# A change to a kernel

A Trainium2 kernel in raw Bass. Each change is traced through the code before it is run; then its result is given, and at the end why.

## The inputs

From the reference program:

~~~python
D_MODEL = 1024
BATCH = 1
SEQ = 512
DEPTH = 2
QBLK = 128
NORM_EPS = 1e-6
ROPE_BASE = 10000.0
MAX_POS_OFFSET = 4096
A_HEADS = 8
A_HEAD_DIM = 64
IDX_HEADS = 4
IDX_DIM = 64
DSA_TOPK = 256
A_WIDTH = A_HEADS * A_HEAD_DIM
B_HEADS = 4
B_QK_DIM = 64
B_V_DIM = 128
RET_CHUNK = 128
B_WIDTH = B_HEADS * B_V_DIM
C_HEADS = 4
C_QK_DIM = 64
C_V_DIM = 128
C_WIDTH = C_HEADS * C_V_DIM
D_HEADS = 8
D_NOPE_DIM = 64
D_ROPE_DIM = 32
D_V_DIM = 64
D_Q_LORA = 256
D_KV_LORA = 128
D_WIDTH = D_HEADS * D_V_DIM
EVEN_MIX_WIDTH = A_WIDTH + B_WIDTH
ODD_MIX_WIDTH = C_WIDTH + D_WIDTH
EVEN_WIDTHS = (A_WIDTH, A_WIDTH, A_WIDTH, A_WIDTH,
               IDX_HEADS * IDX_DIM, IDX_DIM, IDX_HEADS,
               B_HEADS * B_QK_DIM, B_HEADS * B_QK_DIM,
               B_WIDTH, B_WIDTH)
ODD_WIDTHS = (C_HEADS * 2 * C_QK_DIM, C_HEADS * 2 * C_QK_DIM,
              C_WIDTH, C_WIDTH,
              D_Q_LORA, D_KV_LORA, D_ROPE_DIM, D_WIDTH)
EVEN_IN = sum(EVEN_WIDTHS)
DEPTH_2 = 1
def setup_inputs(seed=0):
    out = dict(first_inputs(seed))
    for name, value in second_inputs(seed + 1).items():
        if name != "x":
            out[name + "_2"] = value
    return out
def setup_inputs(seed=0):
    import zlib
    import numpy as np
    out = dict(_drawn_inputs(seed))
    spreads = {}
    factors = {'diff_subln': 24.474,
     'mla_q_norm': 8.0,
     'mla_kv_norm': 8.0,
     'ffn1_norm_2': 4.303,
     'mix_norm_2': 2.78,
     'hgrn_lb_logits_2': 5.255,
     'hgrn_out_norm_2': 6.952,
     'gdn_out_norm_2': 5.898,
     'ffn2_norm_2': 4.919}
    for name, (base, spread) in spreads.items():
        noise = np.random.default_rng([zlib.crc32(name.encode()), seed]).standard_normal(out[name].shape)
        drawn = base * np.exp(spread * noise) if base else spread * noise
        out[name] = __import__('jax').numpy.asarray(drawn.astype(out[name].dtype))
    for name, factor in factors.items():
        out[name] = (out[name] * factor).astype(out[name].dtype)
    return out
~~~

## The kernel

This version passes the check below. Parts that the changes do not touch are left out, as marked.

~~~python
from contextlib import ExitStack
import numpy as np
import concourse.bass as bass
from concourse import mybir
F32 = mybir.dt.float32
I32 = mybir.dt.int32
ALU = mybir.AluOpType
ACT = mybir.ActivationFunctionType
AX = mybir.AxisListType
P = 128
T = 512
NT = T // P
# ... lines 13 to 26 left out
B_H, B_K, B_V = 4, 64, 128
EV = dict(aq=0, ak=512, av=1024, ag=1536, iq=2048, ik=2304, iw=2368, bq=2372, bk=2628, bv=2884, bg=3396)
C_H, C_K, C_V = 4, 64, 128
M_H, M_N, M_R, M_V = 8, 64, 32, 64
M_QL, M_KL = 256, 128
M_Q = M_N + M_R
# ... lines 33 to 47 left out
def constants():
# ... lines 49 to 64 left out
    gam = 1.0 - 2.0 ** (-5.0 - np.arange(B_H))
# ... lines 66 to 147 left out
class Program:
    def __init__(self, nc, ctx, A, out, stages):
# ... lines 150 to 161 left out
        self.row = sb("norm_row", [P, D])
# ... lines 163 to 168 left out
        sem = lambda name: ctx.enter_context(nc.semaphore(name))
        self.sem = sem
# ... lines 171 to 199 left out
        self.steps = {"dve": sem("dve_step"), "act": sem("act_step"), }
        self.step_n = {"dve": 0, "act": 0}
# ... lines 202 to 232 left out
        self.probs_ready = sem("probs_ready")
        self.queries_rotated = sem("queries_rotated")
# ... lines 235 to 240 stand in the diff
        self.softplus_exp = sem("softplus_exp")
        self.softplus_in = sem("softplus_in")
# ... lines 243 to 248 left out
        self.cum_scaled = sem("cum_scaled")
        self.decays_beta = sem("decays_beta")
        self.decays_used = sem("decays_used")
        self.products_ready = sem("products_ready")
# ... lines 253 to 286 left out
    def const(self, name, n=None):
        a, b = self.const_at[name]
        return self.consts[:, a:b]
# ... lines 290 to 303 left out
        bank = among[at % len(among)]
# ... lines 305 to 307 left out
    def bank(self, key):
        return self.psum[:, self.jobs[key][0], :]
    def turn(self, key):
        return self.jobs[key][1]
    def full_of(self, key):
        return self.bank_full[self.jobs[key][0]]
    def free_of(self, key):
        return self.bank_free[self.jobs[key][0]]
    def one_more(self, who):
        self.step_n[who] += 1
        return self.steps[who]
# ... lines 319 to 327 left out
def pe_transpose(K, pe, key, src, n_cols=P):
    bank = K.next_bank(key)
# ... lines 330 to 334 left out
def pe_token_major(K, pe, key, act, n_cols, k0=0, nk=KD, col=0, blk=None, started=False, tiles=range(NT)):
    slot = K.ring[:, blk % SLOTS]
    for t in tiles:
        bank = K.next_bank((key, t))
# ... lines 339 to 346 left out
def pe_feature_major(K, pe, key, act, cols, blk, started=False):
    slot = K.ring[:, blk % SLOTS]
    for n, c in enumerate(cols):
        bank = K.next_bank((key, n))
# ... lines 351 to 357 left out
def pe_square(K, pe, key, act, after=None):
# ... lines 359 to 362 left out
def pe_square_half(K, pe, key, act, blk, half, k0, nk, after=None):
    slot = K.ring[:, blk % SLOTS]
    for t in range(NT):
        bank = pe_fresh(K, pe, (key, half, t))
# ... lines 367 to 374 left out
    K.banks_in_turn = LOW_BANKS
# ... lines 376 to 379 left out
        bank = pe_fresh(K, pe, (key, 0, t))
# ... lines 381 to 384 left out
    K.banks_in_turn = HIGH_BANKS
# ... lines 386 to 393 left out
    K.banks_in_turn = ALL_BANKS
# ... lines 395 to 399 left out
def pair(ap):
    return ap.rearrange("p (q t) -> p q t", q=2)
def quarters(K, blk, nk, inner=None):
# ... lines 403 to 420 left out
def pe_seven(K, pe, key, blk, nk, act, weights, tokens, token_major, inner=None, late_sums=False):
# ... lines 422 to 431 left out
        bank = pe_fresh(K, pe, (key, name))
# ... lines 433 to 447 left out
def dve_weight_sums(K, dve, blk, nk, weights, used, inner=None):
# ... lines 449 to 459 left out
def dve_token_sums(K, dve, act, nk, tokens, but_last=False, used=None):
# ... lines 461 to 477 left out
def dve_product(K, dve, key, name, out, other, op=ALU.add, scale=None, keep=False):
    key = (key, name)
    bank = K.bank(key)
    if len(out.shape) == 3:
        bank = pair(bank)
    dve.wait_ge(K.full_of(key), K.turn(key))
    if scale is None:
        ins = dve.tensor_tensor(out, other, bank, op)
    else:
        ins = dve.scalar_tensor_tensor(out, bank, scale, other, ALU.mult, ALU.add)
# ... lines 488 to 496 left out
def dve_seven_added(K, dve, key, quarter, copied, base, scale, between=None, finish=None):
# ... lines 498 to 520 left out
def dve_seven_fresh(K, dve, key, quarter, base, between=None):
# ... lines 522 to 532 left out
def mean_square(K, t, half=None):
# ... lines 534 to 537 left out
    elif s in ("ffn1", "ffn2"):
# ... lines 539 to 542 left out
def pe_next_norm(K, pe, s, same_banks=False):
    rows = scaled_rows(K, s)
    def turn(t):
        K.norm_n["pe"] += 1
        pe.wait_ge(K.rows_scaled, K.norm_n["pe"])
        for half in range(2):
            key = (s, "next", t, half)
            bank = K.next_bank(key, (K.jobs[((s, "out"), half, t)][0],) if same_banks else None)
            if K.turn(key) > 1:
                pe.wait_ge(K.free_of(key), K.turn(key) - 1)
            for c in range(4):
                kt = 4 * half + c
                last = pe.transpose(bank[:, c * P:(c + 1) * P], rows[:, t, kt * P:(kt + 1) * P], K.const("ident"))
            last.then_inc(K.full_of(key), 1)
    def after(t):
# ... lines 558 to 571 left out
def act_deviation(K, act, at, t, shifted):
    act.wait_ge(K.means_shifted, shifted)
    act.activation(K.stat[:, at + 12 + t:at + 13 + t], K.stat[:, at + 2 * t + 1:at + 2 * t + 2], ACT.Sqrt,
                   bias=K.stat[:, at + 8 + t:at + 9 + t]).then_inc(K.deviations, 1)
# ... lines 576 to 579 left out
        ins = act.activation(K.h_t[:, c, t * P:(t + 1) * P], K.bank(key)[:, c * P:(c + 1) * P], ACT.Copy,
                             scale=K.gains[:, gain + c:gain + c + 1])
# ... lines 582 to 669 left out
def pe_setup(K, pe, s):
# ... lines 671 to 673 left out
    bank = K.next_bank("gains")
    n = GAIN_COUNT
    pe.transpose(bank[:, 0:n], stage[0:n, 0, :], K.const("ident")[0:n, 0:n]).then_inc(K.full_of("gains"), 1)
    after = pe_next_norm(K, pe, "setup")
# ... lines 678 to 681 left out
def act_setup(K, act, s):
# ... lines 683 to 689 left out
    for t in range(NT):
# ... lines 691 to 694 left out
        act.activation(K.stat[:, 140 + t:141 + t], mean_square(K, t, 1), ACT.Sqrt,
                       bias=K.eps[:, 0:1]).then_inc(K.deviations, 1)
# ... lines 697 to 759 left out
        ins = dve.tensor_scalar(red[:, n, :], red[:, n, :], -3.1415925, None, ALU.max)
# ... lines 761 to 781 left out
    V = {}
# ... lines 783 to 794 left out
    V = ffn_views(K)
# ... lines 796 to 814 left out
    V = ffn_views(K)
# ... lines 816 to 825 left out
    before = ((s, FFN_BLOCKS - 1), "p2")
# ... lines 827 to 831 left out
        before = ((s, "out", n), "p2")
# ... lines 833 to 870 left out
    V = ffn_views(K)
# ... lines 872 to 931 left out
def over(ap, n, axis=1):
    shape = list(ap.shape)
    shape.insert(axis, n)
    return ap.unsqueeze(axis).to_broadcast(shape)
def attention_buffers(K, at):
    masked, at = K.carve(at, 2, T)
# ... lines 938 to 940 left out
def pe_attention(K, pe, tag, steps, bufs, beside=None, together=1):
# ... lines 942 to 974 left out
def act_attention(K, act, tag, steps, bufs, beside=None, ahead=None):
    masked, probs, probs_t = bufs
    n_steps, base = len(steps), K.att_base[tag]
    for n in range(n_steps + 1):
        if ahead:
            ahead(n)
        if n < n_steps:
# ... lines 982 to 985 left out
            act.activation(probs[:, n % 2, 0:nk], masked[:, n % 2, 0:nk], ACT.Exp,
                                  bias=K.stat[:, 20 + n % 4:21 + n % 4], scale=steps[n]["scale"],
# ... lines 988 to 998 left out
def dve_attention(K, dve, tag, steps, bufs, beside=None, together=1):
    masked, _, _ = bufs
# ... lines 1001 to 1004 left out
        bank = K.bank((tag, "s", n))
# ... lines 1006 to 1018 left out
        bank = K.bank((tag, "o", i))
# ... lines 1020 to 1092 left out
    V, e = {}, 0
# ... lines 1094 to 1096 left out
        V[name], e = K.carve(e, *shape)
# ... lines 1098 to 1103 left out
        V[name], e = K.carve(e, *shape)
# ... lines 1105 to 1116 left out
def even_steps(K, V):
    steps = []
    for ct in range(A_H // 2):
        for i, par in ((i, par) for i in range(NT) for par in range(2)):
            h, p, nk = 2 * ct + par, 64 * par, (i + 1) * P
            steps.append(dict(q=V["aq_t"][p:p + 64, ct, i * P:nk], k=V["ak_t"][p:p + 64, ct, 0:nk],
                              v=lambda kb, h=h: V["av"][:, kb, h * 64:(h + 1) * 64],
                              bias=V["select"][:, i - 1, 0:nk] if i else K.const("causal")[:, T - nk:T],
# ... lines 1125 to 1133 left out
        bank = K.next_bank(key, HIGH_BANKS)
# ... lines 1135 to 1139 left out
    V = even_views(K)
    K.banks_in_turn = LOW_BANKS
# ... lines 1142 to 1144 left out
    bank = pe_fresh(K, pe, (s, "ik"))
# ... lines 1146 to 1152 left out
    bank = pe_fresh(K, pe, (s, "ik2"))
    pe.matmul(bank[64:128, :], K.const("ident")[0:64, 0:64], V["ik_t"][0:64, 0, :], start=True,
              stop=True).then_inc(K.full_of((s, "ik2")), 1)
    bank = pe_fresh(K, pe, (s, "iw"))
# ... lines 1157 to 1178 left out
    K.banks_in_turn = LOW_BANKS
# ... lines 1180 to 1184 left out
        K.banks_in_turn = SIDE_BANKS
# ... lines 1186 to 1204 left out
        K.banks_in_turn = LOW_BANKS
    pe_attention(K, pe, "a", even_steps(K, V), V["att"], beside, 2)
    K.banks_in_turn = ALL_BANKS
# ... lines 1208 to 1218 left out
    bank = pe_fresh(K, pe, (s, "u", t))
# ... lines 1220 to 1251 left out
    V = even_views(K)
# ... lines 1253 to 1317 left out
        act.activation(even_quarter(V, EVEN_STREAMS[b], 1, 0), pair(K.bank(key)), ACT.Copy, scale=-1.0).then_inc(K.free_of(key), 1)
# ... lines 1319 to 1371 left out
    V = even_views(K)
# ... lines 1373 to 1446 left out
        ins = dve.tensor_tensor(m, m, V["bg"][:, t, :], ALU.mult)
# ... lines 1448 to 1458 left out
    ins = dve.tensor_tensor(V["kz"][:, t, :].rearrange("p (h c) -> p h c", h=B_H),
                            k.rearrange("p (h c) -> p h c", h=B_H), over(K.const("zeta"), 64, 2), ALU.mult)
# ... lines 1461 to 1463 left out
    bank = K.bank((s, "u", t))
# ... lines 1465 to 1500 left out
    V, e = {}, 0
# ... lines 1502 to 1505 left out
        V[name], e = K.carve(e, *shape)
# ... lines 1507 to 1511 left out
        V[name], e = K.carve(e, *shape)
# ... lines 1513 to 1524 left out
def diff_steps(K, V):
    steps = []
    for h in range(C_H):
        for i in range(NT):
            for half, out in ((0, "o1"), (1, "o2")):
                p, nk = 64 * half, (i + 1) * P
                steps.append(dict(q=V["cq_t"][p:p + 64, h, i * P:nk], k=V["ck_t"][p:p + 64, h, 0:nk],
                                  v=lambda kb, h=h: V["cv"][:, kb, h * P:(h + 1) * P],
                                  bias=K.const("causal")[:, T - nk:T], scale=C_K ** -0.5,
                                  out=V[out][:, i, h * P:(h + 1) * P]))
    return steps
def mla_steps(K, V):
    steps = []
    for h in range(M_H):
        for i in range(NT):
            nk = (i + 1) * P
            steps.append(dict(q=V["q_t"][0:M_Q, h % 4, i * P:nk], k=V["k_t"][0:M_Q, h % 4, 0:nk],
                              v=lambda kb, h=h: V["v"][:, kb, h * M_V:(h + 1) * M_V],
                              bias=K.const("causal")[:, T - nk:T], scale=M_Q ** -0.5,
# ... lines 1544 to 1553 left out
    V = odd_views(K)
# ... lines 1555 to 1574 left out
    K.banks_in_turn = LOW_BANKS
# ... lines 1576 to 1595 left out
        K.banks_in_turn = SIDE_BANKS
# ... lines 1597 to 1607 left out
        K.banks_in_turn = LOW_BANKS
# ... lines 1609 to 1643 left out
def act_odd(K, act, s):
    V = odd_views(K)
    for t in range(NT):
        key = ((s, "lat"), t)
        act.wait_ge(K.full_of(key), K.turn(key))
        act.copy(V["lat"][:, t, :], K.bank(key)[:, 0:M_QL + M_KL + M_R]).then_inc(K.free_of(key), 1)
# ... lines 1650 to 1654 left out
    act.activation(K.stat[:, 48:52], K.stat[:, 40:44], ACT.Sqrt, bias=K.eps[:, 0:1], scale=1.0 / M_QL).then_inc(K.one_more("act"), 1)
    act.activation(K.stat[:, 52:56], K.stat[:, 44:48], ACT.Sqrt, bias=K.eps[:, 0:1], scale=1.0 / M_KL).then_inc(K.latent_squares, 1)
    for name in ODD_BLOCKS:
        key = ((s, name), "p1")
        act.wait_ge(K.full_of(key), K.turn(key))
        act.copy(odd_quarter(V, name)(0, 0), pair(K.bank(key))).then_inc(K.free_of(key), 1)
        if name == "cq":
            for c in range(3):
# ... lines 1663 to 1665 left out
                act.activation(V["lat_t"][:, c, :], K.bank(key), ACT.Copy, scale=K.gains[:, gain:gain + 1]).then_inc(K.free_of(key), 1)
# ... lines 1667 to 1673 left out
    def beside_mla(n):
        h = (n + 5) // 4
        if 2 <= h < M_H and n % 4 == 3:
            act.wait_ge(K.full_of((s, "q_t", h)), K.turn((s, "q_t", h)))
            act.copy(V["q_t"][0:M_Q, h % 4, :], K.bank((s, "q_t", h))[0:M_Q, :]).then_inc(K.free_of((s, "q_t", h)), 1)
        h = (n + 4) // 4
        if 2 <= h < M_H and n % 4 == 0:
            act.wait_ge(K.full_of((s, "k_t", h)), K.turn((s, "k_t", h)))
            act.copy(V["k_t"][0:M_Q, h % 4, :], K.bank((s, "k_t", h))[0:M_Q, :]).then_inc(K.free_of((s, "k_t", h)), 1)
# ... lines 1683 to 1707 left out
def act_odd_stream(K, act, s, V, tile):
# ... lines 1709 to 1711 left out
    act.copy(V[name][:, t, :], K.bank(key)).then_inc(K.free_of(key), 1)
# ... lines 1713 to 1716 left out
def act_latents_up(K, act, s, V):
    for t in range(NT):
        for n, (c0, c1) in enumerate(((0, 512), (512, 768))):
            key = (s, "uq", t, n)
            act.wait_ge(K.full_of(key), K.turn(key))
            act.copy(V["qd"][:, t, c0:c1], K.bank(key)[:, 0:c1 - c0]).then_inc(K.free_of(key), 1)
    for t in range(NT):
        for n in range(2):
# ... lines 1725 to 1729 left out
            act.copy(full, bank[:, :, 0:M_N]).then_inc(K.one_more("act"), 1)
            act.copy(values, bank[:, :, M_N:M_N + M_V]).then_inc(K.free_of(key), 1)
def dve_odd(K, dve, s):
    V = odd_views(K)
# ... lines 1734 to 1751 left out
    def beside_diff(n):
# ... lines 1753 to 1760 left out
        if n in range(8, 12):
# ... lines 1762 to 1767 left out
            dve.tensor_copy(full[:, :, M_N:M_Q], rope.to_broadcast([P, M_H, M_R])).then_inc(
# ... lines 1769 to 1814 left out
    V = {}
# ... lines 1816 to 1844 left out
    V["y_h"], e = K.carve(e, NT, D)
    return V
# ... lines 1847 to 1854 stand in the diff
    for name, shape in (("state_s", (4, P)), ("decayed", (4, P)), ("resid", (4, P)), ("v_new", (4, P)),
                        ("q_state", (4, P)), ("kte", (2 * 4, P))):
        V[name], e = K.carve(e, *shape)
# ... lines 1858 to 1860 left out
        V[name], e = K.carve(e, n)
# ... lines 1862 to 1870 left out
def pe_mix(K, pe, s):
    V = mix_views(K)
    pe.wait_ge(K.taps_landed, 16)
    bank = pe_fresh(K, pe, (s, "taps"))
    pe.transpose(bank[:, 0:P], K.conv_w[:], K.const("ident")).then_inc(K.full_of((s, "taps")), 1)
# ... lines 1876 to 1881 left out
    for g in range(2):
        blk = K.next_block()
        pe.wait_ge(K.weight_landed[blk % SLOTS], K.landed_at[blk])
        pe_token_major(K, pe, (s, "hi", g), K.h_t, 512, blk=blk, tiles=HGRN_FIRST[g])
        rest = HGRN_REST[g]
        for lv in range(LEVELS):
# ... lines 1888 to 1896 left out
            if lv < len(rest):
# ... lines 1898 to 1901 left out
                pe_token_major(K, pe, (s, name, g), K.h_t, 512, blk=blk, tiles=[t])
# ... lines 1903 to 1937 left out
    K.banks_in_turn = LOW_BANKS
# ... lines 1939 to 1964 left out
    bank = pe_fresh(K, pe, (s, "gab"))
# ... lines 1966 to 1970 left out
def pe_delta_inputs_turned(K, pe, s, V):
    pe.wait_ge(K.free_of((s, "gab")), K.turn((s, "gab")))
    bank = pe_fresh(K, pe, (s, "gab_t"))
    raw = V["gd_raw"].rearrange("p t c -> p (t c)")
    pe.transpose(bank[:, 0:P], raw, K.const("ident")).then_inc(K.full_of((s, "gab_t")), 1)
def pe_hgrn_scores(K, pe, key, left, right, rows, ahead):
    bank = pe_fresh(K, pe, key)
# ... lines 1978 to 1984 left out
    K.banks_in_turn = WORK_BANKS
    pe.wait_ge(K.hgrn_k_to_end, g + 1)
    for h in range(4):
        bank = pe_fresh(K, pe, (s, "ke", g, h))
# ... lines 1989 to 2006 left out
        bank = pe_fresh(K, pe, (s, "hd", g, j))
# ... lines 2008 to 2013 left out
        bank = pe_fresh(K, pe, (s, "ho", g, j))
# ... lines 2015 to 2020 left out
    K.banks_in_turn = ALL_BANKS
# ... lines 2022 to 2026 left out
        bank = K.next_bank((key, n), FILL_BANKS)
# ... lines 2028 to 2041 left out
        bank = K.next_bank((key, t), FILL_BANKS)
# ... lines 2043 to 2065 left out
        bank = K.next_bank((key, name), FILL_BANKS)
# ... lines 2067 to 2084 left out
def pe_fresh(K, pe, key):
    bank = K.next_bank(key)
    if K.turn(key) > 1:
        pe.wait_ge(K.free_of(key), K.turn(key) - 1)
    return bank
def pe_gdn(K, pe, s, V):
    K.banks_in_turn = SIDE_BANKS
    pe.wait_ge(K.gdn_decays, 1)
    bank = pe_fresh(K, pe, (s, "gam"))
# ... lines 2094 to 2100 stand in the diff
        pe_gdn_prepare(K, pe, s, V, g, fill)
        pe_gdn_inverse_and_state(K, pe, s, V, g, fill)
# ... lines 2103 to 2106 left out
    K.banks_in_turn = ALL_BANKS
# ... lines 2108 to 2120 left out
def pe_gdn_prepare(K, pe, s, V, g, fill):
    c_qk = V["c_qk"][:, 4 * (g % 2):4 * (g % 2) + 4, :]
    for n in range(4):
        pe.wait_ge(K.squared, 4 * g + n + 1)
        bank = pe_fresh(K, pe, (s, "sums", g, n))
        pe.matmul(bank, K.const("ones"), gdn_squares(V, n), start=True, stop=True).then_inc(K.full_of((s, "sums", g, n)), 1)
    pe_take(fill, 6 if g else 8)
# ... lines 2128 to 2134 stand in the diff
            ts = slice(j * P, (j + 1) * P)
            for m in range(2):
# ... lines 2137 to 2146 left out
def gdn_squares(V, n):
    return V["sq" if n < 2 else "c_v"][:, n % 2, :]
# ... lines 2149 to 2159 stand in the diff
    pe.wait_ge(K.blocks_solved, 2 * g + 1)
    banks = [pe_fresh(K, pe, (s, "x5", g, p)) for p in range(2)]
# ... lines 2162 to 2172 left out
    turned = pe_fresh(K, pe, (s, "t5", g))
    banks = [pe_fresh(K, pe, (s, "r5", g, p)) for p in range(2)]
    for u in units:
        ins = pe.matmul(turned[b, 32 * u:32 * u + 32], V["block_t"][b, u, :], x5[b, u, :], start=True, stop=True)
# ... lines 2177 to 2186 left out
    def x6(bank, u):
        return pe.matmul(bank[64:128, 64 * (u % 8):64 * (u % 8) + 64], lower[0:64, u, 64:128], tt[0:64, u, :],
                         start=True, stop=True)
    def r6(bank, u):
        return pe.matmul(bank[0:64, 64 * (u % 8):64 * (u % 8) + 64], V["x6"][64:128, u, :], rr[64:128, u, 64:128],
                         start=True, stop=True)
    bank = pe_fresh(K, pe, (s, "x6", g, 0))
# ... lines 2194 to 2201 left out
    below, above = pe_fresh(K, pe, (s, "x6", g, 1)), pe_fresh(K, pe, (s, "r6", g, 0))
    for u in units[0:8]:
        last = x6(below, u + 8), r6(above, u)
    last[0].then_inc(K.full_of((s, "x6", g, 1)), 1)
    last[1].then_inc(K.full_of((s, "r6", g, 0)), 1)
# ... lines 2207 to 2209 left out
    bank = pe_fresh(K, pe, (s, "r6", g, 1))
    for u in units[8:16]:
        last = r6(bank, u)
    last.then_inc(K.full_of((s, "r6", g, 1)), 1)
    pe_take(fill, 2)
    pe.wait_ge(K.blocks_placed, 6 * g + 6)
    for p in range(2):
        pe.wait_ge(K.free_of((s, "r5", g, p)), K.turn((s, "r5", g, p)))
        pe.wait_ge(K.free_of((s, "r6", g, p)), K.turn((s, "r6", g, p)))
# ... lines 2219 to 2221 left out
    for j in range(NT):
# ... lines 2223 to 2237 left out
        bank = pe_fresh(K, pe, (s, "vn", g, j))
# ... lines 2239 to 2256 left out
        pe.wait_ge(K.products_ready, g + 1)
        bank = pe_fresh(K, pe, (s, "do", g, j))
# ... lines 2259 to 2264 left out
def act_mix(K, act, s):
    V = mix_views(K)
    act.wait_ge(K.full_of((s, "taps")), K.turn((s, "taps")))
    act.copy(K.conv_w[:], K.bank((s, "taps"))[:, 0:P]).then_inc(K.free_of((s, "taps")), 1)
    act.wait_ge(K.lb_shifted, 1)
    act.activation(V["lb"][:, 2:4, :], V["lb"][:, 0:2, :], ACT.Exp).then_inc(K.lb_exps, 1)
    for g in range(2):
# ... lines 2272 to 2278 left out
        if g == 0:
# ... lines 2280 to 2284 left out
            act.copy(K.stat[:, 72:73], K.stat[:, 73:74]).then_inc(K.hgrn_queries, 1)
# ... lines 2286 to 2288 left out
        for lv in range(LEVELS + 2):
            if lv < LEVELS:
                act.wait_ge(K.hgrn_diffs, g * LEVELS + lv + 1)
                w = V["w"][:, lv % 2, :]
                act.activation(w, w, ACT.Exp).then_inc(K.hgrn_decays, 1)
            for t in HGRN_TILES_AFTER[lv]:
                if t < NT:
                    act.wait_ge(K.full_of(((s, "hi", g), t)), K.turn(((s, "hi", g), t)))
                    act.copy(V["v"][:, t, :], K.bank(((s, "hi", g), t))).then_inc(K.free_of(((s, "hi", g), t)), 1)
# ... lines 2298 to 2304 left out
        act.activation(V["w"][:, 0, :], V["b"].rearrange("p h t -> p (h t)"), ACT.Exp).then_inc(K.one_more("act"), 1)
        act.activation(V["b_end"][:, 0, :], V["b"].rearrange("p h (c i) -> p (h c) i", i=CH)[:, :, CH - 1],
                                     ACT.Exp).then_inc(K.one_more("act"), 1)
        act.wait_ge(K.steps["act"], K.step_n["act"])
        act.activation(V["w"][:, 1, :], V["w"][:, 1, :], ACT.Exp).then_inc(K.hgrn_end_decays, 1)
        for h in range(4):
            act.wait_ge(K.full_of((s, "ke", g, h)), K.turn((s, "ke", g, h)))
            act.copy(V["k"][:, h, :], K.bank((s, "ke", g, h))).then_inc(K.free_of((s, "ke", g, h)), 1)
        if g == 0:
            act.wait_ge(K.hgrn_queries_used, 1)
            for h in range(4):
                act.wait_ge(K.full_of(((s, "hq", 1), h)), K.turn(((s, "hq", 1), h)))
                act.copy(V["q"][:, h, :], K.bank(((s, "hq", 1), h))).then_inc(K.free_of(((s, "hq", 1), h)), 1)
# ... lines 2318 to 2331 left out
        act.activation(K.stat[:, 96:112], K.stat[:, 80:96], ACT.Sqrt, bias=K.eps[:, 0:1], scale=1.0 / P).then_inc(K.hgrn_squares, 1)
# ... lines 2333 to 2335 left out
    for kt in range(KD):
        act.wait_ge(K.full_of((s, "o_t", kt)), K.turn((s, "o_t", kt)))
        act.copy(V["o_t"][:, kt, :], K.bank((s, "o_t", kt))).then_inc(K.free_of((s, "o_t", kt)), 1)
        act.wait_ge(K.free_of((s, "o_t", kt)), K.turn((s, "o_t", kt)))
    act_gate(K, act, V["gate_y"], (s, "gate_h", 1), 1, (2, 3))
    for half in range(2):
        key = ((s, "y_h", half), "p1")
        act.wait_ge(K.full_of(key), K.turn(key))
        act.copy(V["y"][:, 0:2, half * BANK:half * BANK + HALF], pair(K.bank(key))).then_inc(K.free_of(key), 1)
        key = (s, "gab_t" if half else "gab")
        act.wait_ge(K.full_of(key), K.turn(key))
        act.copy(V["gd_raw"].rearrange("p t c -> p (t c)"), K.bank(key)[:, 0:P]).then_inc(K.free_of(key), 1)
    act.drain().then_inc(K.phase_met, 1)
    act.wait_ge(K.phase_met, K.phase_end("act"))
    raw, gd = V["gd_raw"], V["gd"]
    act.wait_ge(K.softplus_in, 1)
    act.activation(gd[:, 2, :].rearrange("p (t v) -> p t v", t=NT), raw[:, :, 16:32], ACT.Sigmoid).then_inc(K.one_more("act"), 1)
    act.activation(gd[:, 3, :], gd[:, 1, :], ACT.Abs).then_inc(K.one_more("act"), 1)
    act.wait_ge(K.steps["act"], K.step_n["act"])
    act.activation(gd[:, 3, :], gd[:, 3, :], ACT.Exp, scale=-1.0).then_inc(K.one_more("act"), 1)
    act.activation(V["sc16"], K.small_rows[:, 384:400], ACT.Exp).then_inc(K.softplus_exp, 1)
    act.wait_ge(K.softplus_one, 1)
    act.activation(gd[:, 3, :], gd[:, 3, :], ACT.Ln).then_inc(K.softplus_ln, 1)
    act_gdn(K, act, s, V)
    for n in range(4):
        key = ((s, "y_g", n), "p1")
        act.wait_ge(K.full_of(key), K.turn(key))
        if n < 2:
            act.copy(V["y2"][:, 0:2, n * BANK:n * BANK + HALF], pair(K.bank(key))).then_inc(K.free_of(key), 1)
        else:
# ... lines 2366 to 2368 left out
            act.copy(V["copied2"], K.bank(key)).then_inc(K.free_of(key), 1)
    for kt in range(KD):
# ... lines 2371 to 2373 left out
        act.copy(K.h_t[:, kt, :], K.bank((s, "y_t", kt))).then_inc(K.free_of((s, "y_t", kt)), 1)
# ... lines 2375 to 2377 left out
def act_gate(K, act, dst, key, half, tiles=range(NT)):
    for t in tiles:
        act.wait_ge(K.full_of((key, t)), K.turn((key, t)))
        act.activation(dst[:, t, half * 512:(half + 1) * 512], K.bank((key, t)), ACT.Sigmoid).then_inc(K.free_of((key, t)), 1)
# ... lines 2382 to 2388 stand in the diff
        if n:
            act_gdn_conv_silu(K, act, s, V, 0, n - 1)
# ... lines 2391 to 2407 left out
def act_gdn_pad(K, act, s, V, g, n):
# ... lines 2409 to 2413 left out
    act.copy(V["pad"][:, n % 2, 3:T + 3], K.bank(key)).then_inc(K.one_more("act"), 1)
    if c >= 2:
        act.wait_ge(K.conv_silu, c - 1)
    act.activation(V["acc"][:, n % 2, :], K.bank(key), ACT.Copy, scale=conv_tap(K, g, n, 3)).then_inc(K.free_of(key), 1)
# ... lines 2418 to 2438 left out
def act_gdn_outputs(K, act, s, V, g):
# ... lines 2440 to 2442 left out
    for n in range(4):
        dst = V["og_s"][:, n, :] if g < 3 else V["og_t"][:, 12 + n, :]
        act.wait_ge(K.full_of((s, "og_t", g, n)), K.turn((s, "og_t", g, n)))
# ... lines 2446 to 2455 stand in the diff
        key = (s, "sums", g, n)
        act.wait_ge(K.full_of(key), K.turn(key))
        act.activation(gdn_squares(V, n), K.bank(key), ACT.Ln, bias=K.eps[:, 0:1]).then_inc(K.free_of(key), 1)
    for n in range(4):
        key = (s, "sums", g, n)
        act.wait_ge(K.free_of(key), K.turn(key))
        act.activation(gdn_squares(V, n), gdn_squares(V, n), ACT.Exp, scale=-0.5).then_inc(K.inverse_norms, 1)
# ... lines 2463 to 2469 left out
    for m in range(2):
        act.wait_ge(K.full_of((s, "k_tok", g, m)), K.turn((s, "k_tok", g, m)))
        src = K.bank((s, "k_tok", g, m)).rearrange("p (t c) -> p t c", t=NT)
        act.copy(V["k_tok"][:, :, m * P:(m + 1) * P], src).then_inc(K.free_of((s, "k_tok", g, m)), 1)
# ... lines 2474 to 2483 left out
def act_gdn_values(K, act, s, V, g, n):
    act.wait_ge(K.full_of((s, "v_tok", g, n)), K.turn((s, "v_tok", g, n)))
    src = K.bank((s, "v_tok", g, n)).rearrange("p (t c) -> p t c", t=NT)
    act.copy(V["v_tok"][:, :, n * P:(n + 1) * P], src).then_inc(K.free_of((s, "v_tok", g, n)), 1)
def act_gdn_inverse_and_state(K, act, s, V, g):
    key = (s, "x5", g, 0)
    act.wait_ge(K.full_of(key), K.turn(key))
    act.copy(V["x5"][32:64].rearrange("p u c -> p (u c)"), K.bank(key)[32:64, :]).then_inc(K.free_of(key), 1)
    key = (s, "t5", g)
    act.wait_ge(K.full_of(key), K.turn(key))
    act.activation(V["tt"][32:64, :, 0:32], K.bank(key)[32:64, :].rearrange("p (u c) -> p u c", c=32), ACT.Copy,
# ... lines 2495 to 2497 left out
    act.activation(V["rr"][0:32, :, 32:64], K.bank(key)[0:32, :].rearrange("p (u c) -> p u c", c=32), ACT.Copy,
# ... lines 2499 to 2502 left out
    act.copy(V["x6"][64:128, 0:8, :].rearrange("p u c -> p (u c)"), K.bank(key)[64:128, :]).then_inc(K.free_of(key), 1)
# ... lines 2504 to 2513 left out
    for j in range(NT):
        col = j * 16 + 4 * g
# ... lines 2516 to 2527 left out
        act.copy(V["v_new"].rearrange("p v t -> p (v t)"), K.bank(key)).then_inc(K.free_of(key), 1)
# ... lines 2529 to 2541 left out
    act.activation(K.stat[:, 96:112], K.stat[:, 80:96], ACT.Sqrt, bias=K.eps[:, 0:1], scale=1.0 / P).then_inc(K.output_deviations, 1)
def act_gdn_keys_to_end(K, act, s, V, g, j):
    if g or j >= 2:
        before = (g, j - 2) if j >= 2 else (g - 1, j + 2 if j == 0 else 1)
# ... lines 2546 to 2549 left out
    col = j * 16 + 4 * g
    for v in range(4):
        ins = act.activation(V["kte"][:, 4 * (j % 2) + v, :], V["k_tok"][:, j, (v // 2) * P:(v // 2 + 1) * P], ACT.Copy,
                             scale=V["gd"][:, 6, col + v:col + v + 1])
# ... lines 2554 to 2564 left out
def dve_mix(K, dve, s):
    V = mix_views(K)
# ... lines 2567 to 2581 left out
    for g in range(2):
# ... lines 2583 to 2615 left out
        def scores(lv):
            if lv == 0:
                key, bank = banked(LEVELS)
                dve.tensor_tensor(near, bank, over(K.const("diagonal"), 4 * NT), ALU.mult).then_inc(K.free_of(key), 1)
# ... lines 2620 to 2639 left out
        key, bank = banked(LEVELS - 1)
# ... lines 2641 to 2645 left out
        dve.tensor_tensor(V["w"][:, 1, :].rearrange("p (c i) -> p c i", i=CH),
                                 ends[:, :, CH - 1:CH].to_broadcast([P, 4 * NC, CH]), ends, ALU.subtract).then_inc(K.hgrn_to_end, 1)
# ... lines 2648 to 2699 left out
    raw, gd = V["gd_raw"], V["gd"]
    g4 = lambda i: gd[:, i, :].rearrange("p (t v) -> p t v", t=NT)
    dve.tensor_tensor(g4(1), raw[:, :, 0:16], over(K.small_rows[:, 400:416], NT), ALU.add).then_inc(K.softplus_in, 1)
    dve.wait_ge(K.softplus_exp, 1)
    dve.tensor_scalar(gd[:, 3, :], gd[:, 3, :], 1.0, None, ALU.add).then_inc(K.softplus_one, 1)
    dve.wait_ge(K.softplus_ln, 1)
    dve.scalar_tensor_tensor(gd[:, 3, :], gd[:, 1, :], 0.0, gd[:, 3, :], ALU.max, ALU.add).then_inc(K.one_more("dve"), 1)
    dve.wait_ge(K.steps["dve"], K.step_n["dve"])
    dve.tensor_tensor(g4(3), g4(3), over(V["sc16"], NT), ALU.mult).then_inc(K.one_more("dve"), 1)
    dve.wait_ge(K.steps["dve"], K.step_n["dve"])
    dve.tensor_scalar(gd[:, 0, :], gd[:, 3, :], -1.0, None, ALU.mult).then_inc(K.gdn_decays, 1)
# ... lines 2711 to 2744 left out
def dve_head_norm(K, dve, o, col, gain, gate, squares, n_squares, done):
# ... lines 2746 to 2748 left out
    for t in range(NT):
        for h in range(4):
            n = t * 4 + h
            x = o[:, t, col + h * P:col + (h + 1) * P]
# ... lines 2753 to 2755 left out
    for t in range(NT):
        x = o[:, t, col:col + 512]
        ins = dve.tensor_tensor(x, x, gate[:, t, :], ALU.mult)
# ... lines 2759 to 2763 left out
def dve_gdn(K, dve, s, V):
    gd = V["gd"]
    dve.memset(V["pad"][:, :, 0:3], 0.0).then_inc(K.delta_entered, 1)
    dve.wait_ge(K.free_of((s, "gam")), K.turn((s, "gam")))
    dve.tensor_scalar(gd[:, 7, :], gd[:, 4, :], -1.0, None, ALU.mult).then_inc(K.one_more("dve"), 1)
    dve.tensor_tensor(gd[:, 6, :], gd[:, 6, :], gd[:, 2, :], ALU.mult).then_inc(K.one_more("dve"), 1)
# ... lines 2770 to 2776 left out
def dve_gdn_conv(K, dve, s, V, g, n):
    key = ((s, "gqk", g), n) if n < 4 else ((s, "gv", g), n - 4)
    dve.wait_ge(K.free_of(key), K.turn(key))
    acc, x = V["acc"][:, n % 2, :], V["pad"][:, n % 2, :]
    for i in range(2):
# ... lines 2782 to 2796 stand in the diff
    dve.wait_ge(K.steps["dve"], K.step_n["dve"])
    for t in range(NT):
# ... lines 2799 to 2801 left out
            ins = dve.scalar_tensor_tensor(x, x, K.stat[:, 112 + n:113 + n], V["z"][:, t, h * P:(h + 1) * P], ALU.mult, ALU.mult)
            ins.then_inc(K.outputs_gated if n == 15 else K.one_more("dve"), 1)
# ... lines 2804 to 2813 stand in the diff
                      K.bank(key).rearrange("p (m w) -> p m w", m=2), over(K.const("pair"), 2), ALU.mult).then_inc(K.free_of(key), 1)
    dve.wait_ge(K.steps["dve"], K.step_n["dve"])
    dve.wait_ge(K.free_of(key), K.turn(key))
    two = lambda w: masked[:, :, w, :].unsqueeze(2).to_broadcast([P, 2, 2, P])
    by_head = lambda ap: ap.rearrange("p (m r) t -> p m r t", r=2)
    if j == 0 and g:
        dve.wait_ge(K.full_of((s, "og_t", g - 1, 3)), K.turn((s, "og_t", g - 1, 3)))
# ... lines 2821 to 2830 stand in the diff
        c = V["c_qk"][:, 4 * (g % 2) + n, :]
# ... lines 2832 to 2839 stand in the diff
    dve_gdn_conv(K, dve, s, V, g, 5)
    bm, bt = V["bm"], V["bt"]
    dve.wait_ge(K.blocks_gathered, 16 * (g + 1))
    units = V["diag"].rearrange("p u c -> p c u").unsqueeze(2).to_broadcast([P, 32, 2, 4 * NT])
# ... lines 2844 to 2846 left out
    for j in range(31):
        rows, cols = 31 - j, min(j + 1, 16)
        column = bm[:, 32 * j + j + 1:32 * j + 32].unsqueeze(2).to_broadcast([P, rows, cols])
        row = over(bt[:, 16 * j:16 * j + cols], rows)
        outer = V["bx"][:, 0:rows * cols].rearrange("p (i c) -> p i c", c=cols)
        rest = bt[:, 16 * (j + 1):512].rearrange("p (i c) -> p i c", c=16)[:, :, 0:cols]
        dve.tensor_tensor(outer, column, row, ALU.mult).then_inc(K.one_more("dve"), 1)
# ... lines 2854 to 2859 left out
def dve_gdn_inverse_and_state(K, dve, s, V, g):
# ... lines 2861 to 2866 left out
    dve.tensor_scalar(V["rr"][64:96, :, 96:128], K.bank(key)[64:96, :].rearrange("p (u c) -> p u c", c=32), -1.0, None,
# ... lines 2868 to 2872 left out
    key = (s, "r6", g, 1)
    dve.wait_ge(K.full_of(key), K.turn(key))
    dve.tensor_scalar(V["rr"][0:64, 8:16, 64:128], K.bank(key)[0:64, :].rearrange("p (u c) -> p u c", c=64), -1.0, None,
                      ALU.mult).then_inc(K.free_of(key), 1)
    state, decayed = V["state_s"], V["decayed"]
    for j in range(NT):
        col = j * 16 + 4 * g
        if j:
            key = (s, "ks", g, j)
            dve.wait_ge(K.full_of(key), K.turn(key))
            for v in range(4):
                ins = dve.scalar_tensor_tensor(V["resid"][:, v, :], K.bank(key)[:, v * P:(v + 1) * P],
                                               V["gd"][:, 7, col + v:col + v + 1], V["v_tok"][:, j, v * P:(v + 1) * P],
                                               ALU.mult, ALU.add)
                ins.then_inc(K.free_of(key) if v == 3 else K.residual_ready, 1)
            if j < NT - 1:
                ends = V["gd"][:, 5, col:col + 4].unsqueeze(2).to_broadcast([P, 4, P])
# ... lines 2890 to 2893 left out
        elif g < 3:
# ... lines 2895 to 2908 left out
def dve_gdn_output(K, dve, s, V, g, j):
# ... lines 2910 to 2912 left out
    if j:
        dve.wait_ge(K.free_of((s, "qs", g, j)), K.turn((s, "qs", g, j)))
# ... lines 2915 to 2922 stand in the diff
    for g in range(4):
        if g:
            pool.wait_ge(K.free_of(("mix", "og_t", g - 1, 3)), K.turn(("mix", "og_t", g - 1, 3)))
# ... lines 2926 to 2928 left out
        for h in range(2):
            ones = K.halves[:, h:h + 1].to_broadcast([P, 16])
            pool.tensor_copy(V["bt"][:, 256 * h:256 * (h + 1):17], ones).then_inc(K.identity_set, 1)
        pool.wait_ge(K.identity_set, 3 * (g + 1))
        for j in range(NT):
            pool.wait_ge(K.lower_ready, NT * g + j + 1)
            for b in range(4):
                rows, units = slice(32 * b, 32 * b + 32), slice(4 * j, 4 * j + 4)
                pool.tensor_copy(V["diag"][rows, units, :], V["lower"][rows, units, rows]).then_inc(K.blocks_gathered, 1)
        pool.wait_ge(K.blocks_solved, 2 * g + 1)
        for b in range(2):
            rows = slice(32 * b, 32 * b + 32)
            pool.tensor_copy(V["tt"][rows, :, rows], V["block"][rows]).then_inc(K.blocks_placed, 1)
        pool.wait_ge(K.blocks_solved, 2 * g + 2)
# ... lines 2943 to 2948 stand in the diff
def sp_final(K, sp):
    final = final_rows(K)
# ... lines 2951 to 2954 left out
PE_STAGES = {"even": pe_even, "odd": pe_odd, "ffn1": pe_ffn, "mix": pe_mix, "ffn2": pe_ffn}
ACT_STAGES = {"even": act_even, "odd": act_odd, "ffn1": act_ffn, "mix": act_mix, "ffn2": act_ffn}
DVE_STAGES = {"even": dve_even, "odd": dve_odd, "ffn1": dve_ffn, "mix": dve_mix, "ffn2": dve_ffn}
STAGES = ("even", "odd", "ffn1", "mix", "ffn2")
ROW_OF = {"even": ("post_norm", 0), "odd": ("post_norm", 1)}
def build(nc, A, out, stages=STAGES):
    with ExitStack() as ctx:
        K = Program(nc, ctx, A, out, stages)
        K.eps = ctx.enter_context(nc.sbuf_tensor("eps", [P, 1], F32))
        K.trig = ctx.enter_context(nc.sbuf_tensor("trig", [P, 2, NT * 48], F32))
        K.gd_raw = ctx.enter_context(nc.sbuf_tensor("delta_raw", [P, NT, 32], F32))
        K.halves = ctx.enter_context(nc.sbuf_tensor("block_halves", [P, 2], F32))
# ... lines 2967 to 2972 stand in the diff
        K.norm_n = {"pe": 0}
        K.added = {"act": 0, "shifts": 0}
        K.outs_n = 0
        K.squared_n = 0
        K.following = {s: (stages[n + 1] if n + 1 < len(stages) else None) for n, s in enumerate(stages)}
        K.rows_landed = 0
        K.rows_used = 0
        K.att_base, base = {}, 0
# ... lines 2981 to 3001 left out
        def _(sp):
            sp_setup(K, sp)
            for i, blk in enumerate(K.blocks):
# ... lines 3005 to 3009 left out
                for at, src in blk:
                    if at == "uq":
                        dst = slot[:, 0:3, :].rearrange("p a b -> p (a b)").rearrange("p (k c) -> p k c", k=2)
                    elif at == "ukv":
# ... lines 3014 to 3019 left out
        def _(pool):
            rows = [ROW_OF[s] for s in stages if s in ROW_OF] + [("final_norm_2", None)]
            for n, (name, i) in enumerate(rows):
# ... lines 3023 to 3036 left out
                pool.dma_start(K.row[:], src.to_broadcast([P, D])).then_inc(K.row_landed, 16)
# ... lines 3038 to 3055 left out
~~~

## The check

Each version is built for the chip and then run in the instruction-level simulator with its race detector on. The run must end, and the outputs must be finite and agree with the reference within bounds. A version can fail by a data race, a semaphore race, a deadlock, NaN or inf, wrong values, a read of memory that it has not written, or a refusal by the build. The simulator fills memory that was never written with NaN and refuses most reads of bytes that still belong to an earlier tile.

## Change 1, to the kernel above

~~~diff
--- before.py
+++ after.py
@@ -235,6 +235,9 @@
         self.retention_states = sem("retention_states")
         self.rotated = sem("rotated")
         self.row_used = sem("row_used")
+        self.gam_spilled = sem("gam_spilled")
+        self.gam_rows = sem("gam_rows")
+        self.decays_ready = sem("decays_ready")
         self.streams_joined = sem("streams_joined")
         self.x_reloaded = sem("x_reloaded")
         self.scores_masked = sem("scores_masked")
@@ -1847,8 +1850,8 @@
 def gdn_views(K, V):
     e = 0
     for name, shape in (("c_qk", (2 * 4, T)), ("v_tok", (NT, 512)), ("k_tok", (NT, 256)), ("lower", (4 * NT, P)),
-                        ("rr", (4 * NT, P)), ("tt", (4 * NT, 64)), ("qk", (4 * NT, P)), ("decay", (2, 512)),
-                        ("masked", (2, 512)), ("cums", (2, 512)), ("z", (NT, 512)), ("pad", (2, T + 3)),
+                        ("rr", (4 * NT, P)), ("tt", (4 * NT, 64)), ("qk", (4 * NT, P)), ("decay", (NT, 512)),
+                        ("masked", (2, 512)), ("z", (NT, 512)), ("pad", (2, T + 3)),
                         ("acc", (2, T)), ("c_v", (2, T)), ("sq", (2, T)), ("og_s", (4, T)), ("gd", (8, 64))):
         V[name], e = K.carve(e, *shape)
     serial = e
@@ -2094,7 +2097,8 @@
     K.banks_in_turn = WORK_BANKS
     pe.matmul(bank[:, 0:64], K.const("cum"), V["gd"][:, 0, :], start=True, stop=True)
     pe.matmul(bank[:, 64:128], K.const("ones"), V["gd"][:, 0, :], start=True, stop=True)
-    pe.matmul(bank[:, 128:192], K.const("after"), V["gd"][:, 0, :], start=True, stop=True).then_inc(K.full_of((s, "gam")), 1)
+    pe.matmul(bank[:, 128:192], K.const("after"), V["gd"][:, 0, :], start=True, stop=True)
+    pe.matmul(bank[0:64, 256:256 + P], V["gd"][:, 0, :], K.const("cum"), start=True, stop=True).then_inc(K.full_of((s, "gam")), 1)
     fill = pe_gdn_stream(K, pe, s)
     pe_take(fill, FIRST_LEAD)
     for g in range(4):
@@ -2128,7 +2132,6 @@
     if g:
         pe_gdn_outputs(K, pe, s, V, g - 1)
     for pair in ((0, 1), (2, 3)):
-        pe_gdn_decays(K, pe, s, V, g, pair)
         pe.wait_ge(K.unit_vectors, 4 * g + 4)
         for j in pair:
             bank = pe_fresh(K, pe, (s, "kq", g, j))
@@ -2149,11 +2152,6 @@
 def pe_gdn_values(K, pe, s, V, g, n):
     pe.wait_ge(K.conv_silu, 8 * g + 5 + n)
     pe_transpose(K, pe, (s, "v_tok", g, n), lambda t: V["c_v"][:, n % 2, t * P:(t + 1) * P])
-def pe_gdn_decays(K, pe, s, V, g, tiles):
-    for j in tiles:
-        pe.wait_ge(K.cum_scaled, NT * g + j + 1)
-        bank = pe_fresh(K, pe, (s, "diff", g, j))
-        pe.matmul(bank, K.const("after"), V["cums"][:, j % 2, :], start=True, stop=True).then_inc(K.full_of((s, "diff", g, j)), 1)
 def pe_gdn_inverse_and_state(K, pe, s, V, g, fill):
     lower, rr, tt, x5 = V["lower"], V["rr"], V["tt"], V["x5"]
     units = range(4 * NT)
@@ -2382,7 +2380,11 @@
 def act_gdn(K, act, s, V):
     bank = K.bank((s, "gam"))
     act.wait_ge(K.full_of((s, "gam")), K.turn((s, "gam")))
+    act.copy(V["masked"][0:64, 0, 0:P], bank[0:64, 256:256 + P]).then_inc(K.one_more("act"), 1)
+    act.activation(V["gd"][:, 1, :], bank[:, 0:64], ACT.Copy, scale=-1.0).then_inc(K.one_more("act"), 1)
     act.activation(V["gd"][:, 4:7, :].rearrange("p a b -> p (a b)"), bank[:, 0:192], ACT.Exp).then_inc(K.free_of((s, "gam")), 1)
+    act.wait_ge(K.steps["act"], K.step_n["act"])
+    act.dma_start(K.gam_dram.rearrange("a (c t) -> (a c) t", t=P), V["masked"][0:64, 0, 0:P]).then_inc(K.gam_spilled, 16)
     for n in range(5):
         if n < 4:
             act_gdn_pad(K, act, s, V, 0, n)
@@ -2446,10 +2448,12 @@
         act.activation(dst, K.bank((s, "og_t", g, n)), ACT.Copy,
                        scale=K.gains[:, gain:gain + 1]).then_inc(K.free_of((s, "og_t", g, n)), 1)
 def act_gdn_decay(K, act, s, V, g, j):
-    act.wait_ge(K.full_of((s, "diff", g, j)), K.turn((s, "diff", g, j)))
-    if j >= 2:
-        act.wait_ge(K.decays_used, 3 * g + j - 1)
-    act.activation(V["decay"][:, j % 2, :], K.bank((s, "diff", g, j)), ACT.Exp).then_inc(K.free_of((s, "diff", g, j)), 1)
+    col = j * 16 + 4 * g
+    act.wait_ge(K.gam_rows, 16 * (g + 1))
+    for v in range(4):
+        row = V["decay"][:, j, v * P:(v + 1) * P]
+        ins = act.activation(row, row, ACT.Exp, bias=V["gd"][:, 1, col + v:col + v + 1])
+    ins.then_inc(K.decays_ready, 1)
 def act_gdn_prepare(K, act, s, V, g):
     act_gdn_pad(K, act, s, V, g, 4)
     for n in range(4):
@@ -2782,15 +2786,6 @@
         dve.scalar_tensor_tensor(acc, x[:, i:T + i], conv_tap(K, g, n, i), acc, ALU.mult, ALU.add).then_inc(K.one_more("dve"), 1)
         dve.wait_ge(K.steps["dve"], K.step_n["dve"])
     dve.scalar_tensor_tensor(acc, x[:, 2:T + 2], conv_tap(K, g, n, 2), acc, ALU.mult, ALU.add).then_inc(K.conv_done, 1)
-def dve_gdn_cums(K, dve, s, V, g, j):
-    if j >= 2:
-        dve.wait_ge(K.full_of((s, "diff", g, j - 2)), K.turn((s, "diff", g, j - 2)))
-    elif g:
-        dve.wait_ge(K.full_of((s, "diff", g - 1, j + 2)), K.turn((s, "diff", g - 1, j + 2)))
-    col = j * 16 + 4 * g
-    rates = V["gd"][:, 0, col:col + 4].unsqueeze(2).to_broadcast([P, 4, P])
-    dve.tensor_tensor(V["cums"][:, j % 2, :].rearrange("p (v t) -> p v t", v=4), over(K.const("cum"), 4), rates,
-                      ALU.mult).then_inc(K.cum_scaled, 1)
 def dve_gdn_outputs(K, dve, s, V, g):
     dve.wait_ge(K.output_deviations, g + 1)
     dve.reciprocal(K.stat[:, 112:128], K.stat[:, 96:112]).then_inc(K.one_more("dve"), 1)
@@ -2804,10 +2799,10 @@
 def dve_gdn_products(K, dve, s, V, g, j):
     col = j * 16 + 4 * g
     beta = V["gd"][:, 2, col:col + 4].unsqueeze(2).to_broadcast([P, 4, P])
-    decay = V["decay"][:, j % 2, :].rearrange("p (v t) -> p v t", v=4)
+    decay = V["decay"][:, j, :].rearrange("p (v t) -> p v t", v=4)
     masked = V["masked"][:, j % 2, :].rearrange("p (m w t) -> p m w t", m=2, w=2)
-    dve.wait_ge(K.free_of((s, "diff", g, j)), K.turn((s, "diff", g, j)))
-    dve.tensor_tensor(decay, decay, beta, ALU.mult).then_inc(K.one_more("dve"), 1)
+    dve.wait_ge(K.decays_ready, NT * g + j + 1)
+    dve.scalar_tensor_tensor(decay, decay, 1.0, beta, ALU.min, ALU.mult).then_inc(K.one_more("dve"), 1)
     key = (s, "kq", g, j)
     dve.wait_ge(K.full_of(key), K.turn(key))
     dve.tensor_tensor(V["masked"][:, j % 2, :].rearrange("p (m w) -> p m w", m=2),
@@ -2821,10 +2816,8 @@
     ins = dve.tensor_tensor(by_head(V["lower"][:, 4 * j:4 * j + 4, :]), two(0), by_head(decay), ALU.mult)
     ins.then_inc(K.lower_ready, 1)
     ins = dve.tensor_tensor(by_head(V["qk"][:, 4 * j:4 * j + 4, :]), two(1), by_head(decay), ALU.mult)
-    ins.then_inc(K.products_ready if j == NT - 1 else K.decays_used, 1)
+    ins.then_inc(K.products_ready if j == NT - 1 else K.one_more("dve"), 1)
 def dve_gdn_prepare(K, dve, s, V, g):
-    dve_gdn_cums(K, dve, s, V, g, 0)
-    dve_gdn_cums(K, dve, s, V, g, 1)
     if g:
         dve_gdn_outputs(K, dve, s, V, g - 1)
     for n in range(4):
@@ -2832,8 +2825,6 @@
         scale = DK ** -0.5 if n < 2 else 1.0
         dve.wait_ge(K.inverse_norms, 4 * g + n + 1)
         dve.scalar_tensor_tensor(c, gdn_squares(V, n), scale, c, ALU.mult, ALU.mult).then_inc(K.unit_vectors, 1)
-    dve_gdn_cums(K, dve, s, V, g, 2)
-    dve_gdn_cums(K, dve, s, V, g, 3)
     for j in range(NT):
         dve_gdn_products(K, dve, s, V, g, j)
     dve_gdn_conv(K, dve, s, V, g, 4)
@@ -2915,8 +2906,13 @@
         dve.tensor_tensor(o, V["q_state"].rearrange("p v t -> p (v t)"), K.bank(key), ALU.add).then_inc(K.free_of(key), 1)
     else:
         dve.tensor_copy(o, K.bank(key)).then_inc(K.free_of(key), 1)
+def pool_gdn_rows(K, pool, V, g):
+    rows = K.gam_dram.rearrange("a (j g c) -> a g j c", j=NT, g=4)[:, g]
+    pool.dma_start(V["decay"], rows.to_broadcast([P, NT, 512])).then_inc(K.gam_rows, 16)
 def pool_gdn(K, pool, V):
     pool.wait_ge(K.delta_entered, 1)
+    pool.wait_ge(K.gam_spilled, 16)
+    pool_gdn_rows(K, pool, V, 0)
     pool.memset(V["rr"], 0.0).then_inc(K.triangles_zeroed, 1)
     pool.memset(V["tt"], 0.0).then_inc(K.triangles_zeroed, 1)
     pool.wait_ge(K.triangles_zeroed, 2)
@@ -2943,6 +2939,9 @@
         for b in (2, 3, 0, 1):
             rows = slice(32 * b, 32 * b + 32)
             pool.tensor_copy(V["rr"][rows, :, rows], V["block_t"][rows]).then_inc(K.blocks_placed, 1)
+        if g < 3:
+            pool.wait_ge(K.products_ready, g + 1)
+            pool_gdn_rows(K, pool, V, g + 1)
     pool.wait_ge(K.outputs_spilled, 48)
     pool.wait_ge(K.delta_done, 1)
     pool.dma_start(V["og_t"][:, 0:12, :], K.og_dram[:, 0:12, :]).then_inc(K.outputs_reloaded, 16)
@@ -2967,6 +2966,7 @@
         K.sc16 = ctx.enter_context(nc.sbuf_tensor("delta_rates", [P, 16], F32))
         K.y_dram = nc.dram_tensor("y_spill", [P, NT, D], F32).ap() if "mix" in stages else None
         if "mix" in stages:
+            K.gam_dram = nc.dram_tensor("decay_rows", [1, 64 * P], F32).ap()
             K.og_dram = nc.dram_tensor("outputs_spill", [P, 2 * KD, T], F32).ap()
         K.y_spilled, K.y_reloaded = K.sem("y_spilled"), K.sem("y_reloaded")
         K.lam = ctx.enter_context(nc.sbuf_tensor("lam", [P, 8], F32))
~~~

### Trace

1. The hunks in order.
   - `Program`: adds semaphores `gam_spilled`, `gam_rows`, `decays_ready`.
   - `gdn_views`: `decay` goes from (2,512) to (NT,512); `cums` (2,512) goes.
   - `pe_gdn`: a fourth matmul into the `gam` bank, partitions 0:64, columns 256:384, now carries the increment.
   - `pe_gdn_prepare`, `pe_gdn_decays`: the "diff" matmuls and the `cum_scaled` wait go.
   - `act_gdn`: copy into `masked[0:64,0,0:P]`, negated cumulative sums into `gd[:,1,:]`, a wait, a DMA to `gam_dram`.
   - `act_gdn_decay`: four in-place Exps with a bias per tile, then `decays_ready`.
   - `dve_gdn_cums` and its calls go; `dve_gdn_products` waits on `decays_ready`, clamps with `ALU.min`, and replaces `decays_used` by a step.
   - `pool_gdn_rows`: a broadcast DMA into `decay`, once per g.
   - `build`: `gam_dram` [1, 8192].

2. Space. Before, `decay` + `masked` + `cums` = 3·1024 floats; after, 2048 + 1024 = 3072. The carve total is unchanged, and `z`, `pad`, `gd` and the rest keep their addresses. `masked` now lies on the old `cums`, and the upper half of `decay` on the old `masked`. Three semaphores are added while `cum_scaled` and `decays_used` remain allocated; the total is left out.

3. Fourth matmul. The stationary operand is `gd[:,0,:]` [128,64] and the moving operand `cum` [128,128], so the output is [64,128]: row c = 16j+4g+v, column t, the sum over k≤t of the rate. Columns 256:384 fit a 512-float bank. Does its start erase the earlier three results? The Trainium skill's PSUM page says `first_mm` clears bits over the bank, not data, and nothing accumulates later in this bank. The three earlier blocks survive. TensorE completes matmuls in program order, so one increment on the fourth covers all four.

4. ACT reads of the bank. The copy, the negation and the Exp all precede the `free_of gam` increment, which sits on the last of them on a FIFO engine. `bank[:, 0:64]` is the cumulative sum by token, so `gd[:,1,:]` = −cum[s].
   Is slot 1 still wanted? DVE reads it in `scalar_tensor_tensor(gd[:, 3, :], gd[:, 1, :], 0.0, ...)`, which precedes `gdn_decays`, on which PE waits before `gam`. The later printed users take slots 0, 2, 5, 6, 7. The slot is free.

5. Spill. `act.wait_ge(K.steps["act"], K.step_n["act"])` covers both new steps, so the copy has landed before the DMA starts and `gd[:,1]` before its use as a bias. `gam_dram` as "(c t)" gives 64 rows of 128, matching the source [64,128]. The issuer is ACT, an HWDGE issuer, with plain fp32.
   Is the `masked` region free of the former phase? ACT has passed `act.wait_ge(K.phase_met, K.phase_end("act"))` earlier in `act_mix`, before `act_gdn`.

6. Reload layout. "a (j g c) -> a g j c" has c=512: element j·2048+g·512+v·128+t. The spill puts c=16j+4g+v at 128c+t = 2048j+512g+128v+t. They agree for g=0, j=0; g=2, j=1 (3072); and g=3, j=3 (7680..8191, the end). The [1,4,512] view broadcasts to [128,4,512], equal to `decay`; a source may repeat.
   DRAM order: the first Pool DMA follows `pool.wait_ge(K.gam_spilled, 16)`, a full count, and later ones sit behind it on the same engine.

7. `decay` reuse. For g=0, ACT waits `gam_rows` ≥16. DVE waits `decays_ready` ≥1..4. Pool then waits `products_ready` ≥1, incremented by the last `qk` product of j=3, behind all other DVE reads of `decay`, before loading g=1. ACT waits 32. At g=3 ACT waits 64, and four DMAs in total supply it. Each DMA begins only after the former one's value was consumed, so partial counts cannot mix. All ACT Exps of a group ended before the DVE products that follow them. Closed by `pool.wait_ge(K.products_ready, g + 1)`.

8. `masked` reuse: can DVE overwrite `masked[:,0,:]` while the spill reads it? DVE first waits `decays_ready` ≥1, ACT posted that after `gam_rows` ≥16, and Pool issued that after `gam_spilled` ≥16. The chain orders the spill before the write.

9. Deadlock: Pool issues rows g+1 at the end of trip g, before the next trip's `free_of(("mix", "og_t", g - 1, 3))` wait. What it needs is `products_ready` g+1, which DVE gives in prepare(g), ahead of the solve Pool has already waited for through `blocks_solved`. No circle appears. PE's rotation over WORK_BANKS loses four turns per group; each reuse through `pe_fresh` still waits. The bank lists and the middle of `pe_gdn_prepare` are left out, so a bank-order circle cannot be excluded by a printed line.

10. Removed waits. `decays_used` was waited on, in the printed lines, only by the removed ACT wait; `cum_scaled` only by the removed PE function. DVE's old full-of-diff waits guarded `cums`, which is gone. `lower` keeps its guard on `og_t` of g−1. The new `one_more("dve")` after `qk` merely makes the next step wait include it. `decays_ready` counts NT·g+j+1, and ACT posts one per call; the call order is in the omitted part.

11. Arithmetic. Old: sum over s<k≤t, zero when t<s, hence decay 1 there. New: exp(cum[t]−cum[s]), identical for t≥s. For t<s the exponent is positive. `(decay min 1.0) * beta` returns it to 1·beta, matching the old value, and the pair mask follows. Operands are legal: [P,1] bias, fp32 immediate, broadcast `beta`.
    Rounding: the difference of two fp32 sums loses some accuracy, small for sums in the hundreds.

12. Does the Exp overflow? In the corner s=127, t=0 the exponent is the sum of 127 rates softplus(·)·exp(·). A mean rate above about 0.7 passes 88.7 and ACT writes inf. The input draw for these rates is left out, so that size is open. The next reader is DVE: min(inf, 1.0) = 1.0, so no inf × 0 arises and no NaN leaves. `act_gdn_decay` is followed by no other printed reader of `decay` before the clamp. Only a check that refuses inf at the instruction writing it would object, and the printed text does not settle that.

13. Weighing. Layout, ordering, reuse and counts all close. The riskiest new access is the broadcast DMA over `decay`, closed by the `products_ready` wait. The remaining exposure is a transient inf in the upper corner before the clamp, then the unseen bank rotation. A pass is the forecast, with the transient inf as the main alternative.

Verdict before the run: it passes the check (chance of passing: 66 in 100).

### Result

The version produced NaN or inf.

~~~text
NonfiniteError: dt.float32@arena_set+14336:[[29824, 128], [1, 128]]_acted has 2978 nonfinite elements, 18.17626953125%
~~~

## Trying a fix

Step 12 found this fault: the inf is refused at the Exp's write, before DVE's `ALU.min`. Its offset 14336 is where the seven views before `decay` end, so the operand is tile j=0, v=0, 128 by 128; 2978 of 16384 elements is the printed 18.176 percent.

~~~diff
--- before.py
+++ after.py
@@ -2382,5 +2382,5 @@
     act.wait_ge(K.full_of((s, "gam")), K.turn((s, "gam")))
     act.copy(V["masked"][0:64, 0, 0:P], bank[0:64, 256:256 + P]).then_inc(K.one_more("act"), 1)
-    act.activation(V["gd"][:, 1, :], bank[:, 0:64], ACT.Copy, scale=-1.0).then_inc(K.one_more("act"), 1)
+    act.copy(V["gd"][:, 1, :], bank[:, 0:64]).then_inc(K.one_more("act"), 1)
     act.activation(V["gd"][:, 4:7, :].rearrange("p a b -> p (a b)"), bank[:, 0:192], ACT.Exp).then_inc(K.free_of((s, "gam")), 1)
     act.wait_ge(K.steps["act"], K.step_n["act"])
@@ -2453,6 +2453,8 @@
     for v in range(4):
         row = V["decay"][:, j, v * P:(v + 1) * P]
-        ins = act.activation(row, row, ACT.Exp, bias=V["gd"][:, 1, col + v:col + v + 1])
-    ins.then_inc(K.decays_ready, 1)
+        act.activation(row, row, ACT.Relu, bias=V["gd"][:, 1, col + v:col + v + 1],
+                       scale=-1.0).then_inc(K.one_more("act"), 1)
+    act.wait_ge(K.steps["act"], K.step_n["act"])
+    act.activation(V["decay"][:, j, :], V["decay"][:, j, :], ACT.Exp, scale=-1.0).then_inc(K.decays_ready, 1)
 def act_gdn_prepare(K, act, s, V, g):
     act_gdn_pad(K, act, s, V, g, 4)
~~~

Relu now gives max(cum[s]-cum[t], 0), and Exp with scale -1.0 gives at most 1 everywhere, unchanged for t at or after s, where the rates are negative. The step wait orders the four Relu writes before the Exp, and ACT waits only on its own steps. No space or semaphore is added. DVE's clamp stays and is harmless. The remaining risk is a fault behind this first Exp, in later row loads, left-out bank lists or call order. Chance of passing: 82 in 100.

The patched version failed with a data race.

~~~text
RaceCondition: Single-core race (core 0)
WRITE(arena) without proper synchronization with prior op WRITE(arena) that updates gam_rows to 32, but this WRITE only waited on gam_rows >= 16. The prior op is SDMA packets on SWDGE queue 0 (qPoolDynamic) engines 0,1,2,3,4,5,6,7,8,9,10,11,12,13,14,15 (#5 on engine 0).
Prior Instruction I-16696 :  PL DMACopy wait:S[products_ready]>=1 out=[dt.float32@arena_set+14336:[[29824, 128], [512, 4], [1, 512]]] in=[dt.float32@decay_rows_set+512:[[0, 128], [2048, 4], [1, 512]]] queue=qPoolDynamic mode=Copy oob_is_err=True cce_op=AluOpType.bypass single_packet=False ant_dge_precooked=False  update:S[gam_rows]+=16
Current Instruction I-14634 : DVE TensorCopy wait:S[bank_full5]>=72 out=[dt.float32@arena_set+2877440:[[29824, 32], [1, 512]]] in=[dt.float32@psum_set+395776:[[4096, 32], [1, 512]]]  update:S[bank_free5]++1
~~~

### A second try, on top of the first

The nonfinite Exp is gone, and a race that it hid now shows. The prior write is Pool's load into `decay` at 14336, waiting `products_ready` >= 1 and bringing `gam_rows` to 32: group 1's rows. The DVE write starts at 2877440 = 96·29824 + 14336: partitions 96 to 127, tile 0 of `decay`, 512 wide, from PSUM column 2560, bank 5. DVE has seen only group 0's rows. This is likely the left-out evacuation of `(s, "x5", g, 1)` into an `x5` laid over `decay`. Group 0's products are done then, but its inverse is not; the old Exp came later. The load must wait for the group's inverse and state. `output_deviations`, posted by ACT's Sqrt behind the state loop, marks that end and also covers other scratch there that may share these bytes.

~~~diff
--- before.py
+++ after.py
@@ -2943,5 +2943,5 @@
             pool.tensor_copy(V["rr"][rows, :, rows], V["block_t"][rows]).then_inc(K.blocks_placed, 1)
         if g < 3:
-            pool.wait_ge(K.products_ready, g + 1)
+            pool.wait_ge(K.output_deviations, g + 1)
             pool_gdn_rows(K, pool, V, g + 1)
     pool.wait_ge(K.outputs_spilled, 48)
~~~

The Sqrt for group g follows the outputs, which need the inverse and `products_ready`, so the load comes after every read of `decay` and every use of `x5`. DVE already waits for `output_deviations` at g + 1 before it gates those outputs, which likely preceded the old decays of the next group, so no circle should appear. The remaining risk is a left-out call order or another view over the longer `decay`. Chance of passing: 77 in 100.

The patched version passed the check.

The pass confirms both patches together, though the patched version was not run on a chip. Relu before the Exp cures the overflow. The `output_deviations` wait cures the race, but holds the load back through the group's state loop, likely longer than needed: the overlap of load and state is given up. That `x5` lies over `decay` was guessed from left-out lines, and the pass does not prove it. The clamp in `dve_gdn_products` could now go.

## Why change 1 failed

Two rules decide. The stated check lists NaN or inf as a failure, and the first message shows it applied to an intermediate value in the arena. Before the change the exponent was a masked sum of negative rates, at most 0, so nothing could overflow.

The second rule is that two writes to the same bytes need an order between them, whichever view names the bytes. `products_ready` orders the next load only behind the reads of `decay`. It says nothing of the DVE write that followed in the inverse. Before the change the next group's first write to `decay` was ACT's Exp. It waited for a "diff" matmul, which PE issued after its own part of the previous group's inverse and state.

On a chip (not run) the old clamp would turn an inf, or any other value above 1.0, into 1.0 before any product, so likely only the checker objects to the inf. The unordered DMA is a hazard on a chip as well.

The trace in hindsight. Step 12 set its fault aside: "Only a check that refuses inf at the instruction writing it would object, and the printed text does not settle that." The check lists NaN or inf as a failure of its own, beside the demand that the outputs be finite, and does not limit it to the outputs. A transient inf should have been counted as a failure.

The step also left the size open although its threshold was low. With the softplus argument at 0 and a rate factor of 1, 127 rates of 0.693 sum to 88.0, just under 88.7, so any head with a modestly larger factor overflows. Step 13 then weighed the fault too lightly.

Steps 7 and 13 are wrong to call the reuse of `decay` closed by `products_ready`. That wait covers the readers under the name `decay`, but the second run showed a DVE write to the same bytes in the inverse phase. With part of `gdn_views` left out, the trace should have kept open that another view shares them. Moving the first write of the next group from ACT to Pool lost the order that the wait for the "diff" matmul had given.

Step 4's list of later slots omits slot 4, which `dve_gdn` reads, but slot 1 is free all the same. The bank-order circle that step 9 could not exclude did not appear: the patched version also lacks the "diff" turns and ran to its end.

To carry over. When a masked sum in an exponent is replaced by a difference of cumulative sums, bound the exponent over the discarded triangle as well; a clamp placed after the Exp does not satisfy a check that refuses inf on the way. When a buffer's first write moves to another engine, order it behind every earlier use of those bytes, under other view names too, and not only behind the readers of the buffer's own name.
